# A change to a kernel

A Trainium2 kernel in raw Bass. Each change is traced through the code before it is run; then its result is given, and at the end why.

## The inputs

From the reference program:

~~~python
D_MODEL = 1024
BATCH = 1
SEQ = 128
DEPTH = 1
DEC_BATCH = 1
DEC_SEQ = 1024
PAST_LEN = 128
GRID_W = 64
GLA_HEADS = 4
GLA_KEY = D_MODEL // 2
GLA_VAL = D_MODEL
GLA_DK = GLA_KEY // GLA_HEADS
GLA_DV = GLA_VAL // GLA_HEADS
GATE_RANK = 16
GLA_TAU = 16.0
GLA_CHUNK = 64
S5_WIDTH = D_MODEL
S5_GROUP = 16
S5_GROUPS = S5_WIDTH // S5_GROUP
S5_STATE = 64
S5_CHUNK = 128
LRU_WIDTH = 3 * D_MODEL // 2
LRU_BLOCK = 128
LRU_BLOCKS = LRU_WIDTH // LRU_BLOCK
LRU_CONV = 4
LRU_C = 8.0
MLP_HIDDEN = 4 * D_MODEL
ALPHA = (2.0 * DEPTH) ** 0.25
BETA = (8.0 * DEPTH) ** -0.25
IN_WIDTHS = (GLA_KEY, GLA_KEY, GLA_VAL, GLA_VAL, 2 * GATE_RANK, S5_WIDTH, LRU_WIDTH, LRU_WIDTH, 3 * D_MODEL)
IN_COLS = sum(IN_WIDTHS)
kernel_name = "hybrid_gla_s5_rglru_flow_step"
F32 = jnp.float32
~~~

The reference program's inputs, by name, type and shape:

~~~text
x_prompt: float32 [1, 128, 1024]
x_sample: float32 [1, 1024, 1024]
state_gla: float32 [1, 1, 2, 4, 128, 256]
state_s5_re: float32 [1, 1, 2, 64, 64]
state_s5_im: float32 [1, 1, 2, 64, 64]
state_lru: float32 [1, 1, 2, 1536]
c: float32 [1, 1024]
c_ctx: float32 [1024]
w_ada: float32 [1, 1024, 6144]
b_ada: float32 [1, 6144]
w_in: float32 [1, 1024, 10272]
gla_w_gate: float32 [1, 2, 16, 512]
gla_b_gate: float32 [1, 2, 512]
gla_norm_g: float32 [1, 1024]
s5_lam_re: float32 [1, 2, 64, 64]
s5_lam_im: float32 [1, 2, 64, 64]
s5_log_step: float32 [1, 2, 64]
s5_b_re: float32 [1, 64, 64, 16]
s5_b_im: float32 [1, 64, 64, 16]
s5_c_re: float32 [1, 64, 16, 64]
s5_c_im: float32 [1, 64, 16, 64]
s5_d: float32 [1, 1024]
s5_w_glu: float32 [1, 1024, 1024]
lru_conv_w: float32 [1, 4, 1536]
lru_conv_b: float32 [1, 1536]
lru_w_a: float32 [1, 2, 12, 128, 128]
lru_b_a: float32 [1, 2, 1536]
lru_w_i: float32 [1, 2, 12, 128, 128]
lru_b_i: float32 [1, 2, 1536]
lru_lam: float32 [1, 2, 1536]
w_br_gla: float32 [1, 1024, 1024]
w_br_s5: float32 [1, 1024, 1024]
w_br_lru: float32 [1, 1536, 1024]
w_out: float32 [1, 1024, 1024]
ln1_g: float32 [1, 1024]
ln1_b: float32 [1, 1024]
ln2_g: float32 [1, 1024]
ln2_b: float32 [1, 1024]
w_mlp_in: float32 [1, 1024, 4096]
w_mlp_out: float32 [1, 4096, 1024]
~~~

## The kernel

This version passes the check below. Parts that the changes do not touch are left out, as marked.

~~~python
from contextlib import ExitStack
import numpy as np
import concourse.bass as bass
from concourse import mybir
F32 = mybir.dt.float32
F32R = mybir.dt.float32r
I32 = mybir.dt.int32
ALU = mybir.AluOpType
ACT = mybir.ActivationFunctionType
P = 128
D = 1024
KD = D // P
TC = 128
TS = 1024
T = TC + TS
NB = 3
BW = T // NB
# ... lines 18 to 21 left out
HEADS = 4
DK = 128
# ... lines 24 to 28 left out
LBLK = 12
CONV = 4
LRU_C = 8.0
NMOD1 = 2 * KD
# ... lines 33 to 35 left out
LXS = TC + 5
XCW = LXW - CONV + 1
XCS = LXS - LXC
GROUPS = 64
S5P = 64
S5I = 16
SCH = 8
NCH = T // SCH
# ... lines 44 to 46 left out
HG = 4
NHG = HID // P // HG
UW = 1024
# ... lines 50 to 60 left out
    def __init__(self, eng, sem, i=0, per=0):
        self.eng, self.sem, self.base, self.per, self.n = eng, sem, i * per, per, 0
    def mark(self, ins):
        ins.then_inc(self.sem, 1)
        self.n += 1
# ... lines 66 to 80 left out
class Early:
    COLS = 4 * T + HEADS * DK + 4 * HEADS + NPAIR + T // 2 + 2 * UW
    def __init__(self, nc, ctx):
        def sb(name, shape, dt=F32):
            return ctx.enter_context(nc.sbuf_tensor(name, shape, dt))
        self.glr, self.q = sb("glr", [P, T]), sb("q", [P, T])
        self.wgate = sb("wgate", [P, HEADS, DK])
        self.params = sb("gla_params", [P, HEADS, 4])
        self.qd, self.ki = sb("qd0", [P, T]), sb("ki0", [P, T])
# ... lines 90 to 95 stand in the diff
        self.zero = ctx.enter_context(nc.sbuf_tensor("zero", [P, 1], F32))[:, 0:1]
        self.psum = ctx.enter_context(nc.psum_tensor("bank", [P, 8 * 512], F32))
        self.bank = [self.psum[:, i * 512:(i + 1) * 512] for i in range(8)]
        self.stage, self.sems = 1, []
    def weight_buffers(self, ctx):
        self.raw, self.hi, self.lo = ([ctx.enter_context(self.nc.sbuf_tensor(f"w{self.stage}_{part}{s}", [P, UW], dt)) for s in range(2)]
                                      for part, dt in (("raw", F32), ("hi", F32R), ("lo", F32R)))
    def sem(self, name):
        self.sems.append(self.nc.alloc_semaphore(name=f"stage{self.stage}_{name}"))
        return self.sems[-1]
    def end_stage(self):
        self.nc.clear_and_free_semaphores(self.sems)
        self.nc.all_engine_barrier()
        self.stage, self.sems = self.stage + 1, []
def low_parts(pool, lo, raw, hi):
    for x in range(0, UW, UW // 4):
        part = slice(x, x + UW // 4)
        ins = pool.tensor_tensor(lo[:, part], raw[:, part], hi[:, part].bitcast(F32), ALU.subtract)
    return ins
class Stream:
    def __init__(self, core, name):
        self.core = core
        self.raw, self.hi, self.lo = [r[:] for r in core.raw], core.hi, core.lo
        self.raw_in = [core.sem(f"{name}_raw_in{s}") for s in range(2)]
        self.hi_done = core.sem(f"{name}_hi_done")
        self.split_done = core.sem(f"{name}_split_done")
        self.proj_done = core.sem(f"{name}_proj_done")
        self.bank_free = [core.sem(f"{name}_bank_free{s}") for s in range(2)]
# ... lines 124 to 128 left out
    def load(self, sync, u, par, src, width=UW):
        sync.wait_ge(self.split_done, u + 1)
        sync.dma_start(self.raw[par][:, 0:width], src).then_inc(self.raw_in[par], 16)
    def split(self, pool, u, par, q, groups_before, width=UW, used=None):
        pool.wait_ge(self.raw_in[par], 16 * q + 16)
        if used is None:
            pool.wait_ge(self.proj_done, groups_before + PROJ0)
        else:
            pool.wait_ge(used[0], used[1])
        w = slice(0, width)
        pool.tensor_tensor(self.hi[par][:, w], self.raw[par][:, w], self.core.zero.to_broadcast([P, width]),
                           ALU.add).then_inc(self.hi_done, 1)
        pool.wait_ge(self.hi_done, u + 1)
        pool.tensor_tensor(self.lo[par][:, w], self.raw[par][:, w], self.hi[par][:, w].bitcast(F32),
                           ALU.subtract).then_inc(self.split_done, 1)
# ... lines 144 to 151 left out
    def project(self, pe, u, par, q, rhi, rlo, set_=None, nk=KD, k0=0, wait_split=True, start=True, stop=True,
                free=None):
# ... lines 154 to 168 left out
def modulate_and_lru(core, hhi, hlo, mod, lctx, gctx):
    nc, dram = core.nc, core.dram
    with ExitStack() as ctx:
        ctx.callback(core.end_stage)
        def sb(name, shape, dt=F32):
            return ctx.enter_context(nc.sbuf_tensor(name, shape, dt))
        def sem(name):
            return core.sem(name)
        NSR, NSC = 4, 5
        S = Stream(core, "lru")
        with ExitStack() as early:
            def tmp_sb(name, shape):
                return early.enter_context(nc.sbuf_tensor(name, shape, F32))
# ... lines 182 to 184 left out
            crow = tmp_sb("crow", [P, 2, D])
# ... lines 186 to 190 left out
        s5_lam = lctx.enter_context(nc.sbuf_tensor("lam", [P, 3, GROUPS], F32))
# ... lines 192 to 198 left out
        it = [sb(f"it{d}", [P, T]) for d in range(2)]
# ... lines 200 to 210 left out
        bada = sb("bada", [P, NMOD1])
# ... lines 212 to 225 left out
        cvec_in, small_in, crow_in, silu_done, row_used, col_used, pos_done, h_done, hi_done, lo_done = (
            sem(n) for n in ("cvec_in", "small_in", "crow_in", "silu_done", "row_used", "col_used", "pos_done", "h_done", "hi_done",
                             "lo_done"))
# ... lines 229 to 254 left out
                def load_row(m):
                    if m >= NSR:
                        sync.wait_ge(row_used, 2 * (m - NSR + 1))
                    sync.dma_start(wrow[m % NSR][:], dram["w_ada_rows"][m]).then_inc(wrow_in[m % NSR], 16)
# ... lines 259 to 678 left out
def gla(core, hhi, hlo, pre, lam):
    nc, dram = core.nc, core.dram
    with ExitStack() as ctx:
        ctx.callback(core.end_stage)
        def sb(name, shape, dt=F32):
            return ctx.enter_context(nc.sbuf_tensor(name, shape, dt))
        def sem(name):
            return core.sem(name)
        S = Stream(core, "gla")
# ... lines 688 to 721 left out
        y_out = [sem(f"y_out{b}") for b in range(NB)]
# ... lines 723 to 726 left out
        LAST = HEADS - 1
# ... lines 728 to 733 left out
        SLOT = [0, 1, 0, 2, 1]
# ... lines 735 to 807 left out
        def last_use(u):
            kind, h, w = UNITS[u]
            if kind == "v":
                key = ("value", h, 0, NPAIR - 1)
                return AT_STEP[key], item_mm, ITEM[key] + 1
            n = FIRST_BAND[UNITS[u]] + NB - 1
            return AT_STEP[n] if n >= PRE_BANDS else BEFORE, band_mm, n + 1
        USED = {u: last_use(max(x for x in range(u) if SLOT[x] == SLOT[u])) for u in range(5, len(SLOT))}
        USED[4] = (BEFORE, band_mm, FIRST_BAND["q", 0, 0] + NB)
# ... lines 817 to 837 left out
        with nc.Block() as block:
# ... lines 839 to 850 left out
                def load(u):
                    src = dram["gla_units"][u] if u < len(UNITS) else dram["s5_units"][u - len(UNITS)]
                    S.load(sync, u, u % 2, src)
# ... lines 854 to 1124 left out
            def _(dve):
# ... lines 1126 to 1296 left out
                normalise(LAST, 2)
                resonate(LAST, 4)
                resonate(LAST, 5)
G4 = 4
# ... lines 1301 to 1307 stand in the diff
        def sb(name, shape, dt=F32):
            return ctx.enter_context(nc.sbuf_tensor(name, shape, dt))
        def sem(name):
            return core.sem(name)
        H1, H2 = slice(0, S5P), slice(S5P, P)
        UNITS_U, UNITS_G = KD, 3 * KD
        UNITS = UNITS_U + UNITS_G
        BANDS_U = NB * UNITS_U
        LEAD = 8
        HELD = 2
        LAST = NBT
        RESET = (NCC, NCS)
        S = Stream(core, "s5")
        S.raw, S.hi, S.lo = S.raw[::-1], S.hi[::-1], S.lo[::-1]
# ... lines 1322 to 1328 left out
        fins = sb("s5_fins", [P, 2, GROUPS])
# ... lines 1330 to 1333 left out
        with ExitStack() as early:
            def tmp_sb(name, shape):
                return early.enter_context(nc.sbuf_tensor(name, shape, F32))
# ... lines 1337 to 1373 left out
        yb = [sb(f"yb{s}", [P, G4, NCH]) for s in range(2)]
        kst = [sb(f"kst{s}", [32, G4, KW]) for s in range(2)]
# ... lines 1376 to 1394 stand in the diff
            return bank[:, :, 0:2 * NCH].rearrange("p b (g c) -> p b g c", c=NCH)
# ... lines 1396 to 1419 left out
        with nc.Block() as block:
            @block.sync
            def _(sync):
# ... lines 1423 to 1485 left out
                for n in range(LAST + 1):
                    for u in units_from(n):
                        load_unit(u)
                    if n + 1 < NBT:
# ... lines 1490 to 1492 left out
                        if n >= 1:
                            sync.wait_ge(rot_done, n)
                        load_tab(n + 1)
                    if n < NBT:
                        sync.wait_ge(item_free, K_ITEM[n] + 1)
                        kd = dram["kd"][n * G4:(n + 1) * G4].rearrange("g j d i -> j g (d i)")
                        ks = kst[n % 2]
                        sync.dma_start(kd[:, :, SCH * S5I:(2 * SCH - 1) * S5I],
# ... lines 1501 to 1507 stand in the diff
                            dst = dram["y_d"][m * G4 * S5I:(m + 1) * G4 * S5I].rearrange("(g i) t c -> i g t c", i=S5I)[:, :, t, :]
                            sync.dma_start(dst, yb[m % 2][t * S5I:(t + 1) * S5I]).then_inc(y_out[m % 2], 16)
                    if n < NBT:
                        sync.wait_ge(kd_out, 32 * n + 32)
                        if n >= 2:
                            sync.wait_ge(item_done, Y_ITEM[n - 2] + 1 + 1)
# ... lines 1514 to 1524 stand in the diff
                st = Chain(pool, pool_s)
                def input_weights(n):
                    gs = slice(n * G4, (n + 1) * G4)
# ... lines 1528 to 1554 left out
                for n in range(LAST + 1):
# ... lines 1556 to 1559 left out
                    if n + 2 < NBT:
# ... lines 1561 to 1566 stand in the diff
                    u, b = divmod(n, NB)
                    par = u % 2
                    if b == 0:
                        pe.wait_ge(S.split_done, u + 3)
# ... lines 1571 to 1573 left out
                    cols = slice(b * BW, (b + 1) * BW)
# ... lines 1575 to 1579 left out
                    mm.then_inc(band_done, 1)
# ... lines 1581 to 1665 left out
            def _(act):
# ... lines 1667 to 1776 left out
                for n in range(LAST + 1):
                    for b in bands(n, 0):
                        evac_gate(b)
                    if n + 1 < NBT:
                        evac_t(n + 1)
                    for b in bands(n, 1):
# ... lines 1783 to 1788 stand in the diff
                            b_blocks(n + 1)
                    for b in bands(n, 2):
                        evac_gate(b)
                    if n + 1 < NBT:
                        decay(n + 1)
                    if n:
# ... lines 1795 to 1800 stand in the diff
                TT, TS_, STT = dve.tensor_tensor, dve.tensor_scalar, dve.scalar_tensor_tensor
                M, A_, SB = ALU.mult, ALU.add, ALU.subtract
                re, im = lam[:, 0, :], lam[:, 1, :]
# ... lines 1804 to 1964 left out
                def states(n):
# ... lines 1966 to 1985 left out
                    dve.sem_inc(scan_done, 1)
# ... lines 1987 to 1997 left out
                    dve.sem_inc(rot_done, 1)
                for n in range(NBT):
                    if n == 1:
# ... lines 2001 to 2024 stand in the diff
        crow, wrow = scr[:, 0:2 * D], scr[:, 2 * D:3 * D]
        junk = core.psum[:, 6 * 512:8 * 512]
        NLATE = 6 * KD - NMOD1
        dot, bada = sb("mrg_dot", [P, NLATE, 2]), sb("mrg_bada", [P, NLATE])
        crow_in, crow_silu, row_in, row_used, bada_in = (
            sem(n) for n in ("crow_in", "crow_silu", "row_in", "row_used", "bada_in"))
# ... lines 2031 to 2035 left out
        gt = [sb(f"gt{s}", [P, T]) for s in range(2)]
        (used, filled, hi_f, glu_done, dve_s, merged_done) = (
            sem(n) for n in ("used", "filled", "hi_f", "glu_done", "dve_s", "merged_done"))
        yin_in = [sem(f"yin_in{s}") for s in range(4)]
        y_out = [sem(f"y_out{s}") for s in range(2)]
        gt_in = [sem(f"gt_in{s}") for s in range(2)]
# ... lines 2042 to 2053 left out
        (ln_in, const_done, vis_mm, act_free, dve_free, mixed, pos_added, xs_done, mean_mm, cent_done, sq_done, qs_done, var_mm,
         rs_done, xh_done, t_done, h_hi, lo_done, xa_done, ahi_done, alo_done, out_done, sum_s, y_stored) = (
            sem(n) for n in ("ln_in", "const_done", "vis_mm", "act_free", "dve_free", "mixed", "pos_added", "xs_done", "mean_mm",
                             "cent_done", "sq_done", "qs_done", "var_mm", "rs_done", "xh_done", "t_done", "h_hi", "lo_done",
# ... lines 2058 to 2063 stand in the diff
        U0 = UNIT[OUT]
        OUT_UNITS = [(4, 0), (5, 1), (0, 2), (1, 3), (2, 4), (3, 5), (6, 0), (7, 1), (4, 0), (5, 1), (6, 0), (7, 1)]
        M0 = U0 + len(OUT_UNITS)
        UG = 2 * HG
        END = M0 + UG * NHG
        SLOT = {U0 + n: slot for n, (_, slot) in enumerate(OUT_UNITS)}
# ... lines 2070 to 2075 left out
        for b, order in enumerate(OUT_ORDER):
# ... lines 2077 to 2102 left out
        for u in range(M0 - 4, END):
            before = [w for w in range(U0, u) if SLOT[w] == SLOT[u]]
# ... lines 2105 to 2110 left out
        def source(u):
            if u < M0:
                return dram["w_out"][OUT_UNITS[u - U0][0]]
            return dram["mlp_units"][u - M0]
        def band_cols(b):
            return slice(b * BW, (b + 1) * BW)
# ... lines 2117 to 2159 stand in the diff
                lo, hi = (x.rearrange("p (c t) -> p c t", t=SCH) for x in (lo, hi))
            dve.tensor_tensor(lo, src, hi, ALU.subtract).then_inc(filled, 1)
        with nc.Block() as block:
            @block.sync
# ... lines 2164 to 2172 stand in the diff
                def lru_units(m):
# ... lines 2174 to 2205 stand in the diff
                    sync.wait_ge(filled, FILL[OUT] + m + 1)
                    sync.dma_start(x1[:, m, :], dram["x_t"][m]).then_inc(x_in[m], 16)
                load(U0)
                load(U0 + 1)
# ... lines 2210 to 2229 left out
                def store_y(b, k0, k1):
                    sync.dma_start(dram["y"].rearrange("k p t -> p k t")[:, k0:k1, band_cols(b)],
                                   x1[:, k0:k1, band_cols(b)]).then_inc(y_stored, 16)
# ... lines 2233 to 2240 left out
                sync.wait_ge(last_done, 2)
                store_y(NB - 1, KD - 2, KD)
                sync.wait_ge(y_stored, 32 * NB + 16)
            @block.gpsimd
            def _(pool):
# ... lines 2246 to 2263 stand in the diff
                for u in range(U0, END):
                    pool.wait_ge(S.hi_done, u + 1)
                    pool.tensor_tensor(WLO[SLOT[u]], S.raw[u % 2], WHI[SLOT[u]].bitcast(F32),
                                       ALU.subtract).then_inc(S.split_done, 1)
                for n in range(TAIL, len(VISITS)):
# ... lines 2269 to 2273 left out
                    if m == 1:
                        ins = pool.tensor_tensor(xs, x1[:, 0, band_cols(b)], xk, ALU.add)
                    elif m:
                        pool.wait_ge(tail_sum, (KD - 2) * b + m - 1)
                        ins = pool.tensor_tensor(xs, xs, xk, ALU.add)
                    if m:
                        ins.then_inc(tail_sum, 1)
            @block.tensor
            def _(pe):
# ... lines 2283 to 2372 left out
                mean(2 * NB - 1, NB - 1)
# ... lines 2374 to 2399 stand in the diff
                    for b in range(NB):
# ... lines 2401 to 2419 stand in the diff
                        act.wait_ge(used, USED0 + USED[OUT] - (8 if u == U0 else 0))
                    else:
                        before = [w for w in range(U0, u) if SLOT[w] == SLOT[u]]
                        done = LAST_USE[before[-1]] if before else AT["in", NHG - 1, HG - 1, NB - 1]
                        act.wait_ge(vis_mm, done + 1)
                    act.activation(WHI[SLOT[u]], S.raw[u % 2], ACT.Copy).then_inc(S.hi_done, 1)
# ... lines 2426 to 2468 left out
                def high(b, ks):
                    for k in ks:
# ... lines 2471 to 2474 left out
                        ins.then_inc(t_done, 1)
                    for k in ks:
                        act.wait_ge(t_done, KD * b + k + 1)
                        act.activation(yhi[:, k, band_cols(b)], sq[:, k, :], ACT.Copy).then_inc(h_hi, 1)
# ... lines 2479 to 2486 left out
                for m in range(KD):
                    if m == KD - 1:
                        unit_hi(U0)
                        unit_hi(U0 + 1)
# ... lines 2491 to 2497 stand in the diff
                unit_hi(U0 + 3)
# ... lines 2499 to 2544 left out
                    final(NB - 1, k)
# ... lines 2546 to 2568 stand in the diff
                    dve.wait_ge(row_in, 16 * a + 16)
                    for c in range(2):
                        dve.scalar_tensor_tensor(junk, wrow, 1.0, crow[:, c * D:(c + 1) * D], ALU.mult, ALU.mult,
                                                 accum_out=dot[:, a, c:c + 1]).then_inc(row_used, 1)
                        dve.wait_ge(row_used, 2 * a + c + 1)
                def modulation():
                    dve.wait_ge(bada_in, 16)
                    st(dve.tensor_tensor(mod[:, NMOD1:6 * KD, :], dot[:], bada[:].unsqueeze(2).to_broadcast([P, NLATE, 2]), ALU.add))
                    st(dve.tensor_scalar(mod[:, 4 * KD:5 * KD, :], mod[:, 4 * KD:5 * KD, :], 1.0, None, ALU.add))
                def norm_vectors():
# ... lines 2579 to 2583 left out
                    st(dve.tensor_tensor(bmod, bmod, mod[:, 3 * KD:4 * KD, :], ALU.add))
                    dve.sem_inc(ln_made, 1)
                def gated(ph, m):
# ... lines 2587 to 2593 stand in the diff
                        if ph == LRU:
                            ins = dve.tensor_tensor(dst, bk, g, ALU.mult)
                            ins.then_inc(S.bank_free[par], 1)
                        else:
                            st(dve.tensor_tensor(g, bk, g, ALU.mult))
                            dve.tensor_tensor(dst, dst, g, ALU.add).then_inc(S.bank_free[par], 1)
                    dve.wait_ge(S.bank_free[par], 3 * (4 * ph + m // 2) + 6)
# ... lines 2601 to 2631 stand in the diff
                def add_grid(n):
# ... lines 2633 to 2762 left out
                for k in range(KD - 2, KD):
                    dve.wait_ge(xh_done, KD * (2 * NB - 1) + k + 1)
                    xk = x1[:, k, band_cols(NB - 1)]
                    dve.tensor_scalar(xk, xk, lnp[:, 2, k:k + 1], lnp[:, 3, k:k + 1], ALU.mult, ALU.add).then_inc(last_done, 1)
def build(nc, dram):
# ... lines 2768 to 2773 stand in the diff
            core.weight_buffers(hctx)
            with ExitStack() as lctx:
# ... lines 2776 to 2785 stand in the diff
def tables():
    quarter = D // 4
# ... lines 2788 to 2796 left out
def layout(a):
    f = {n: np.asarray(v) for n, v in a.items()}
    cols = np.cumsum((0, 512, 512, 1024, 1024, 32, 1024, 1536, 1536, 3072))
    w_in = f["w_in"][0]
    part = [w_in[:, cols[n]:cols[n + 1]] for n in range(9)]
    q, k, v, r, glr, u, lx, ly, gates = part
# ... lines 2803 to 2845 left out
    for i in range(S5I):
        skip[:, i, :, i] = f["s5_d"][0].reshape(GROUPS * S5I // P, P // S5I, S5I)[:, :, i].T
# ... lines 2848 to 2857 stand in the diff
        return np.ascontiguousarray(vec.reshape(KD, P).T)
# ... lines 2859 to 2874 left out
    arrays, dram = {}, {}
    for name, a in layout(inputs).items():
        arrays[f"in_{name}"] = a
        dram[name] = nc.dram_tensor(f"in_{name}", a.shape, mybir.dt.from_np(a.dtype), kind="ExternalInput").ap()
    for name, shape in SCRATCH.items():
        dram[name] = nc.dram_tensor(f"mid_{name}", shape, F32, kind="Internal").ap()
    for name, shape in OUTPUTS.items():
        dram[name] = nc.dram_tensor(f"out_{name}", shape, F32, kind="ExternalOutput").ap()
# ... lines 2883 to 2889 left out
~~~

## The check

Each version is built for the chip and then run in the instruction-level simulator with its race detector on. The run must end, and the outputs must be finite and agree with the reference within bounds. A version can fail by a data race, a semaphore race, a deadlock, NaN or inf, wrong values, a read of memory that it has not written, or a refusal by the build. The simulator fills memory that was never written with NaN and refuses most reads of bytes that still belong to an earlier tile.

## Change 1, to the kernel above

~~~diff
--- before.py
+++ after.py
@@ -90,6 +90,26 @@
         self.mids = sb("mids0", [P, NPAIR])
         self.run = sb("run", [P, T], mybir.dt.bfloat16)
         self.hi, self.lo = sb("gla_hi", [P, UW], F32R), sb("gla_lo", [P, UW], F32R)
+class Merge:
+    LEAD = 2
+    def __init__(self, nc, ctx):
+        def sb(name, shape, dt=F32):
+            return ctx.enter_context(nc.sbuf_tensor(name, shape, dt))
+        self.nc = nc
+        self.x1 = sb("x1", [P, KD, T])
+        self.raw, self.hi, self.lo = ([sb(f"mw_{part}{s}", [P, UW], dt) for s in range(2)]
+                                      for part, dt in (("raw", F32), ("hi", F32R), ("lo", F32R)))
+        self.y = sb("mrg_y", [P, LBLK, 2, T], F32R)
+        self.cols = KD * T + 6 * UW + 2 * LBLK * T
+        self.yb = None
+    def alloc_sems(self):
+        def sem(name):
+            return self.nc.alloc_semaphore(name=f"lead_{name}")
+        self.y_out = [sem(f"y_out{s}") for s in range(2)]
+        self.y_in = [sem(f"y_in{k}") for k in range(KD)]
+        self.w_in = [sem(f"w_in{s}") for s in range(2)]
+        self.w_hi, self.w_lo, self.y_hi, self.y_lo = (sem(n) for n in ("w_hi", "w_lo", "y_hi", "y_lo"))
+        self.sems = self.y_out + self.y_in + self.w_in + [self.w_hi, self.w_lo, self.y_hi, self.y_lo]
 class Core:
     def __init__(self, nc, ctx, dram):
         self.nc, self.ctx, self.dram = nc, ctx, dram
@@ -1301,7 +1321,7 @@
 NBT = GROUPS // G4
 LAGS = SCH + 1
 KW = SCH * S5I
-def s5_and_gates(core, hhi, hlo, lam):
+def s5_and_gates(core, hhi, hlo, lam, merge):
     nc, dram = core.nc, core.dram
     with ExitStack() as ctx:
         ctx.callback(core.end_stage)
@@ -1376,19 +1396,22 @@
         v = sb("s5v", [P, 2, G4, NCH])
         (p_in, act_p, trig, dve_s, pw_done, pq_done, bb_done, lag_mm, lag_done, lag_out, tab_done, tab_in0, tab_in1,
          band_done, band_free, item_done, item_free, w_done, w_free, wt_done, ca_done, pool_s, coef_done, bblk_done,
-         scan_done, rot_done, fin_s, hn_done, kd_out, y_out0, y_out1, fin_out, const_done) = (
+         scan_done, rot_done, fin_s, hn_done, kd_out, fin_out, const_done) = (
             sem(n) for n in (
                 "p_in", "act_p", "trig", "dve_s", "pw_done", "pq_done", "bb_done", "lag_mm", "lag_done", "lag_out",
                 "tab_done", "tab_in0", "tab_in1", "band_done", "band_free", "item_done", "item_free", "w_done", "w_free",
                 "wt_done", "ca_done", "pool_s", "coef_done", "bblk_done", "scan_done", "rot_done", "fin_s", "hn_done",
-                "kd_out", "y_out0", "y_out1", "fin_out", "const_done"))
+                "kd_out", "fin_out", "const_done"))
         blk_clear = sem("blk_clear")
         tab_out = [sem(f"tab_out{s}") for s in range(2)]
         ub_in = [sem(f"ub_in{s}") for s in range(3)]
         wia_in = [sem(f"wia_in{s}") for s in range(2)]
         u_st = [sem(f"u_st{s}") for s in range(2)]
         gate_out = [sem(f"s5_gate_out{s}") for s in range(2)]
-        tab_in, y_out = [tab_in0, tab_in1], [y_out0, y_out1]
+        tab_in = [tab_in0, tab_in1]
+        merge.alloc_sems()
+        y_out, merge.yb = merge.y_out, yb[(NBT - 1) % 2]
+        GATED = 3 + BANDS_U + NB * UNITS_G
         bank_r = core.psum[:, 4 * 512:6 * 512].rearrange("p (b x) -> p b x", b=2)
         bank_i = core.psum[:, 6 * 512:8 * 512].rearrange("p (b x) -> p b x", b=2)
         def w_view(bank):
@@ -1501,7 +1524,17 @@
                                        ks[0:S5I, :, 0:(SCH - 1) * S5I]).then_inc(kd_out, 16)
                         sync.dma_start(kd[:, :, 0:(SCH - 1) * S5I],
                                        ks[S5I:2 * S5I, :, S5I:SCH * S5I]).then_inc(kd_out, 16)
-                    if n:
+                    if n == LAST:
+                        sync.wait_ge(band_done, GATED)
+                        def lead_tile(k):
+                            sync.dma_start(merge.x1[:, k, :], dram["y_lru"][k + 1]).then_inc(merge.y_in[k], 16)
+                        sync.dma_start(merge.raw[0][:], dram["w_br_lru"][0][:, 0:UW]).then_inc(merge.w_in[0], 16)
+                        for k in range(3):
+                            lead_tile(k)
+                        sync.dma_start(merge.raw[1][:, 0:4 * P], dram["w_br_lru"][0][:, UW:UW + 4 * P]).then_inc(merge.w_in[1], 16)
+                        for k in range(3, KD):
+                            lead_tile(k)
+                    elif n:
                         sync.wait_ge(item_free, Y_ITEM[n - 1] + 1 + 1)
                         m = n - 1
                         for t in range(SCH):
@@ -1514,11 +1547,8 @@
                         for s in range(SCH):
                             d0 = (SCH - 1 - s) * S5I
                             sync.dma_start(wias[n % 2][s * S5I:(s + 1) * S5I], kd[:, :, d0:d0 + P]).then_inc(wia_in[n % 2], 16)
-                sync.wait_ge(fin_s, 2 * NBT)
-                sync.dma_start(dram["new_s5"], fins[:]).then_inc(fin_out, 16)
                 sync.wait_ge(fin_out, 16)
                 for s in range(2):
-                    sync.wait_ge(y_out[s], 128 * (NBT // 2))
                     sync.wait_ge(gate_out[s], 16 * (UNITS_G // 2))
             @block.gpsimd
             def _(pool):
@@ -1561,6 +1591,11 @@
                         input_weights(n + 2)
                     splits(bands(n, 2))
                     splits(bands(n, 3))
+                pool.wait_ge(merge.w_hi, 1)
+                low_parts(pool, merge.lo[0], merge.raw[0], merge.hi[0]).then_inc(merge.w_lo, 1)
+                pool.wait_ge(merge.w_hi, 2)
+                pool.tensor_tensor(merge.lo[1][:, 0:4 * P], merge.raw[1][:, 0:4 * P], merge.hi[1][:, 0:4 * P].bitcast(F32),
+                                   ALU.subtract).then_inc(merge.w_lo, 1)
             @block.tensor
             def _(pe):
                 def band(n):
@@ -1783,6 +1818,13 @@
                         evac_gate(b)
                     if n:
                         resets(n - 1)
+                    if n == LAST:
+                        act.wait_ge(fin_s, 2 * NBT)
+                        act.dma_start(dram["new_s5"], fins[:]).then_inc(fin_out, 16)
+                        act.wait_ge(merge.w_in[0], 16)
+                        act.activation(merge.hi[0][:], merge.raw[0][:], ACT.Copy).then_inc(merge.w_hi, 1)
+                        act.wait_ge(merge.y_in[0], 16)
+                        act.activation(merge.y[:, 0, 0, :], merge.x1[:, 0, :], ACT.Copy).then_inc(merge.y_hi, 1)
                     if n < NBT:
                         evac_k(n)
                         if n + 1 < NBT:
@@ -1795,6 +1837,11 @@
                         evac_y(n - 1)
                     for b in bands(n, 3):
                         evac_gate(b)
+                for k in range(1, Merge.LEAD):
+                    act.wait_ge(merge.y_in[k], 16)
+                    act.activation(merge.y[:, k, 0, :], merge.x1[:, k, :], ACT.Copy).then_inc(merge.y_hi, 1)
+                act.wait_ge(merge.w_in[1], 16)
+                act.activation(merge.hi[1][:, 0:4 * P], merge.raw[1][:, 0:4 * P], ACT.Copy).then_inc(merge.w_hi, 1)
             @block.vector
             def _(dve):
                 st = Chain(dve, dve_s)
@@ -2001,24 +2048,29 @@
                         dve.wait_ge(const_done, 1)
                     output_weights(n)
                     states(n)
-def merge_and_mlp(core, mod, x1):
+                for k in range(Merge.LEAD):
+                    dve.wait_ge(merge.y_hi, k + 1)
+                    dve.tensor_tensor(merge.y[:, k, 1, :], merge.x1[:, k, :], merge.y[:, k, 0, :].bitcast(F32),
+                                      ALU.subtract).then_inc(merge.y_lo, 1)
+def merge_and_mlp(core, mod, merge):
     nc, dram = core.nc, core.dram
     with ExitStack() as ctx:
         ctx.callback(core.end_stage)
+        core.sems += merge.sems
         def sb(name, shape, dt=F32):
             return ctx.enter_context(nc.sbuf_tensor(name, shape, dt))
         def sem(name):
             return core.sem(name)
         USED0 = 9
-        GLU, LRU, GLA_, S5_, OUT = range(5)
-        ORDER = [list(range(8)), [8, 9, 10, 11, 0, 1, 2, 3, 4, 5, 6, 7], [8, 9, 10, 11, 0, 1, 2, 3],
-                 [4, 5, 6, 7, 8, 9, 10, 11], list(range(8))]
-        USED = [0, 64, 160, 224, 288]
-        FILL = [0, 8, 20, 28, 36]
-        UNIT = [0, 8, 24, 32, 40]
+        LRU, GLU, GLA_, S5_, OUT = range(5)
+        ORDER = [list(range(12)), list(range(8)), [8, 9, 10, 11, 0, 1, 2, 3], [4, 5, 6, 7, 8, 9, 10, 11], list(range(8))]
+        USED = [0, 96, 160, 224, 288]
+        FILL = [0, 12, 20, 28, 36]
+        UNIT = [0, 16, 24, 32, 40]
+        x1 = merge.x1
+        core.raw, core.hi, core.lo = merge.raw, merge.hi, merge.lo
         S = Stream(core, "mrg")
-        yhi = sb("yhi", [P, LBLK, T], F32R)
-        ylo = sb("ylo", [P, LBLK, T], F32R)
+        yhi, ylo = merge.y[:, :, 0, :], merge.y[:, :, 1, :]
         yin_mem = sb("yin", [P, 4 * T])
         yin = [yin_mem[:, s * T:(s + 1) * T] for s in range(4)]
         scr = sb("mrg_scr", [P, 3 * D])
@@ -2058,6 +2110,8 @@
                              "xa_done", "ahi_done", "alo_done", "out_done", "sum_s", "y_stored"))
         sd_s, ln_made, tail_sum, last_done = sem("sd_s"), sem("ln_made"), sem("tail_sum"), sem("last_done")
         x_in = [sem(f"x_in{m}") for m in range(KD)]
+        GATED = {LRU: 0, GLA_: 1, S5_: 2}
+        WEIGHTS = {GLU: "w_glu", GLA_: "w_br_gla", S5_: "w_br_s5"}
         WHI = [S.hi[0][:], S.hi[1][:]] + [yhi[:, n, 0:UW] for n in (8, 9, 10, 11, 0, 1)]
         WLO = [S.lo[0][:], S.lo[1][:]] + [ylo[:, n, 0:UW] for n in (8, 9, 10, 11, 0, 1)]
         OUT_ORDER = [[4, 5, 0, 1, 2, 3, 6, 7], [6, 7, 0, 1, 2, 3, 4, 5], [4, 5, 0, 1, 6, 7, 2, 3]]
@@ -2117,43 +2171,48 @@
         def parts(b):
             return [(0, 0, TC), (1, TC, BW)] if b == 0 else [(1, b * BW, (b + 1) * BW)]
         loads = []
-        for ph, name, off in ((LRU, "y_lru", 1), (GLA_, "y_gla", 2), (S5_, "y_s5", 0)):
+        for ph, name, off in ((LRU, "y_lru", 1), (GLU, "y_d", 0), (GLA_, "y_gla", 2), (S5_, "y_s5", 0)):
             for k, slot in enumerate(ORDER[ph]):
-                tile = slot if ph == LRU else k
-                loads.append((name, tile + off, slot))
+                loads.append((name, k + off, slot))
         def last_use(ph, slot):
             k = len(ORDER[ph])
             return USED0 + USED[ph] + 7 * k + ORDER[ph].index(slot) + 1
-        free_at = ([None] * 4 + [last_use(GLU, s) for s in range(8)] + [last_use(LRU, s) for s in (8, 9, 10, 11, 0, 1, 2, 3)]
-                   + [last_use(LRU, s) for s in (4, 5, 6, 7)] + [last_use(GLA_, s) for s in (8, 9, 10, 11)])
+        free_at = ([None] * 12 + [last_use(LRU, s) for s in range(8)] + [last_use(LRU, s) for s in (8, 9, 10, 11)]
+                   + [last_use(GLU, s) for s in range(8)] + [last_use(GLA_, s) for s in (8, 9, 10, 11)])
+        def ring(f):
+            return f % 4, 16 * (f // 4 - 1)
         def turned(tile):
             return tile[:].rearrange("p (t c) -> p c t", t=SCH)
-        def issue(act, n):
-            if n < len(loads):
-                name, tile, _ = loads[n]
-                act.dma_start(yin[n % 4][:], dram[name][tile]).then_inc(yin_in[n % 4], 16)
-        def fill_act(act, n, src=None, slot=None, f=None):
+        def issue(act, f):
+            if f < len(loads):
+                name, tile, _ = loads[f]
+                src = dram[name][tile] if name != "y_d" else dram[name][tile * P:(tile + 1) * P].rearrange("p t c -> p (t c)")
+                if name == "y_s5":
+                    act.wait_ge(y_out[tile % 2], 16 * (tile // 2 + 1))
+                act.dma_start(yin[f % 4][:], src).then_inc(yin_in[f % 4], 16)
+        def raw_tile(f):
+            if f < KD:
+                return x1[:, f, :]
+            return turned(yin[f % 4]) if loads[f][0] == "y_d" else yin[f % 4][:]
+        def fill_act(act, f, src=None, slot=None):
             if src is None:
-                _, _, slot = loads[n]
-                f = n + 8
-                if 1 <= n < 4:
-                    act.wait_ge(filled, f)
-                    issue(act, n + 3)
-                elif n >= 6:
+                src, slot = raw_tile(f), loads[f][2]
+                if f >= 14:
                     act.wait_ge(filled, f - 1)
-                    issue(act, n + 2)
-                act.wait_ge(yin_in[n % 4], 16 * (KD // 4 + n // 4 + 1))
-                if free_at[n] is not None:
-                    act.wait_ge(used, free_at[n])
-                src = yin[n % 4][:]
+                    issue(act, f + 2)
+                if f < KD:
+                    act.wait_ge(merge.y_in[f], 16)
+                else:
+                    act.wait_ge(yin_in[f % 4], ring(f)[1])
+                if free_at[f] is not None:
+                    act.wait_ge(used, free_at[f])
             dst = yhi[:, slot, :]
             if len(src.shape) == 3:
                 dst = dst.rearrange("p (c t) -> p c t", t=SCH)
             act.activation(dst, src, ACT.Copy).then_inc(hi_f, 1)
-        def fill_dve(dve, n, src=None, slot=None, f=None):
+        def fill_dve(dve, f, src=None, slot=None):
             if src is None:
-                _, _, slot = loads[n]
-                f, src = n + 8, yin[n % 4][:]
+                src, slot = raw_tile(f), loads[f][2]
             dve.wait_ge(hi_f, f + 1)
             lo, hi = ylo[:, slot, :], yhi[:, slot, :].bitcast(F32)
             if len(src.shape) == 3:
@@ -2164,9 +2223,12 @@
             def _(sync):
                 S.prime(sync)
                 sync.sem_inc(used, USED0)
-                with sync.Fori(0, 4) as i:
-                    for j in range(2):
-                        S.load(sync, 2 * i + j, j, dram["w_glu"][bass.ds(2 * i + j, 1)].rearrange("a p n -> (a p) n"))
+                sync.sem_inc(S.split_done, 2)
+                sync.sem_inc(S.hi_done, 2)
+                sync.sem_inc(S.raw_in[0], 16)
+                sync.sem_inc(S.raw_in[1], 16)
+                sync.sem_inc(hi_f, Merge.LEAD)
+                sync.sem_inc(filled, Merge.LEAD)
                 def tile_of(src, idx, q, par):
                     sync.wait_ge(S.bank_free[par], 3 * q + 3)
                     sync.dma_start(gt[par][:], dram[src][bass.ds(idx, 1)].rearrange("a p n -> (a p) n")).then_inc(gt_in[par], 16)
@@ -2174,32 +2236,59 @@
                     w = dram["w_br_lru"][bass.ds(m, 1)].rearrange("a p n -> (a p) n")
                     S.load(sync, UNIT[LRU] + 2 * m, 0, w[:, 0:UW])
                     S.load(sync, UNIT[LRU] + 2 * m + 1, 1, w[:, UW:UW + 4 * P], 4 * P)
+                def tile_unit(ph, m, par):
+                    S.load(sync, UNIT[ph] + m, par, dram[WEIGHTS[ph]][bass.ds(m, 1)].rearrange("a p n -> (a p) n"))
                 def load_row(a, used_rows):
                     if used_rows is not None:
                         sync.wait_ge(row_used, used_rows)
                     sync.dma_start(wrow, dram["w_ada_rows"][bass.ds(NROW + a, 1)].rearrange("a p n -> (a p) n")).then_inc(row_in, 16)
-                lru_units(0)
+                for f in range(KD, LBLK):
+                    sync.dma_start(yin[f % 4][:], dram["y_lru"][f + 1]).then_inc(yin_in[f % 4], 16)
                 lru_units(1)
+                tile_of("gates", 2 * KD, 0, 0)
+                tile_of("gates", 2 * KD + 1, 0, 1)
+                last = NBT - 1
+                for t in range(SCH):
+                    dst = dram["y_d"][last * G4 * S5I:(last + 1) * G4 * S5I].rearrange("(g i) t c -> i g t c", i=S5I)[:, :, t, :]
+                    sync.dma_start(dst, merge.yb[t * S5I:(t + 1) * S5I]).then_inc(merge.y_out[last % 2], 16)
+                sync.dma_start(crow, dram["crow"].rearrange("c d -> (c d)").partition_broadcast(P)).then_inc(crow_in, 16)
+                sync.dma_start(bada[:], dram["bada"][:, NMOD1:6 * KD]).then_inc(bada_in, 16)
+                for m in range(2, 4):
+                    lru_units(m)
+                    tile_of("gates", 2 * KD + m, m // 2, m % 2)
+                load_row(0, None)
+                lru_units(4)
+                tile_of("gates", 2 * KD + 4, 2, 0)
+                for m in range(5, KD):
+                    lru_units(m)
+                    tile_of("gates", 2 * KD + m, m // 2, m % 2)
+                    for a in (2 * m - 9, 2 * m - 8):
+                        load_row(a, 2 * a)
+                for m in range(2):
+                    tile_unit(GLU, m, m)
+                load_row(7, 14)
+                for m in range(2, KD):
+                    tile_unit(GLU, m, m % 2)
+                    load_row(6 + m, 12 + 2 * m)
+                for m in range(2):
+                    tile_unit(GLA_, m, m)
+                    load_row(14 + m, 28 + 2 * m)
                 for s in range(2):
                     sync.wait_ge(y_out[s], 16 * (KD // 2))
-                tile_of("gates", 2 * KD, 4, 0)
-                load_row(0, None)
-                tile_of("gates", 2 * KD + 1, 4, 1)
-                load_row(1, 2)
-                load_row(2, 4)
+                for m in range(2):
+                    tile_of("gates", m, 4 * GLA_, m)
+                load_row(16, 32)
+                load_row(17, 34)
                 with sync.Fori(1, 4) as i:
                     for j in range(2):
-                        lru_units(2 * i + j)
-                        tile_of("gates", 2 * KD + 2 * i + j, 4 + i, j)
-                        for x in range(2):
-                            load_row(4 * i + 2 * j + x - 1, 8 * i + 4 * j + 2 * x - 2)
-                load_row(2 * KD - 1, 4 * KD - 2)
-                for ph, w, src, t0, a0 in ((GLA_, "w_br_gla", "gates", 0, 2 * KD), (S5_, "w_br_s5", "gates", KD, 3 * KD)):
-                    with sync.Fori(0, 4) as i:
-                        for j in range(2):
-                            S.load(sync, UNIT[ph] + 2 * i + j, j, dram[w][bass.ds(2 * i + j, 1)].rearrange("a p n -> (a p) n"))
-                            tile_of(src, t0 + 2 * i + j, 4 * ph + i, j)
-                            load_row(a0 + 2 * i + j, 2 * a0 + 4 * i + 2 * j)
+                        tile_unit(GLA_, 2 * i + j, j)
+                        tile_of("gates", 2 * i + j, 4 * GLA_ + i, j)
+                        load_row(2 * KD + 2 * i + j, 4 * KD + 4 * i + 2 * j)
+                with sync.Fori(0, 4) as i:
+                    for j in range(2):
+                        tile_unit(S5_, 2 * i + j, j)
+                        tile_of("gates", KD + 2 * i + j, 4 * S5_ + i, j)
+                        load_row(3 * KD + 2 * i + j, 6 * KD + 4 * i + 2 * j)
                 def load(u):
                     S.load(sync, u, u % 2, source(u))
                 def load_x(m):
@@ -2246,18 +2335,13 @@
                 pool.memset(eps[:], LN_EPS).then_inc(const_done, 1)
                 def split(u, par, q, used_at, width=UW):
                     S.split(pool, u, par, q, None, width, (used, used_at + USED0))
-                with pool.Fori(0, 4) as i:
-                    for j in range(2):
-                        split(2 * i + j, j, i, 16 * i + 8 * j - 8)
-                with pool.Fori(0, 4) as i:
-                    for j in range(2):
-                        before = USED[LRU] + 24 * i + 12 * j
-                        split(UNIT[LRU] + 4 * i + 2 * j, 0, 4 + 2 * i + j, before - 4)
-                        split(UNIT[LRU] + 4 * i + 2 * j + 1, 1, 4 + 2 * i + j, before, 4 * P)
-                for ph in (GLA_, S5_):
+                for m in range(1, KD):
+                    split(UNIT[LRU] + 2 * m, 0, m, 12 * m - 4)
+                    split(UNIT[LRU] + 2 * m + 1, 1, m, 12 * m, 4 * P)
+                for ph in (GLU, GLA_, S5_):
                     with pool.Fori(0, 4) as i:
                         for j in range(2):
-                            extra = 4 if ph == GLA_ and j == 0 else 0
+                            extra = 4 if ph == GLU and j == 0 else 0
                             split(UNIT[ph] + 2 * i + j, j, UNIT[ph] // 2 + i, USED[ph] + 16 * i + 8 * j - 8 + extra)
                 pool.wait_ge(row_used, 2 * NLATE)
                 pool.memset(ones, 1.0 / D).then_inc(const_done, 1)
@@ -2374,26 +2458,20 @@
                 variance(2 * NB - 1)
             @block.scalar
             def _(act):
-                def issue_s5(k):
-                    act.dma_start(yin[k % 4][:], dram["y_d"][k * P:(k + 1) * P].rearrange("p t c -> p (t c)")).then_inc(yin_in[k % 4], 16)
-                for k in range(4):
-                    issue_s5(k)
-                act.dma_start(crow, dram["crow"].rearrange("c d -> (c d)").partition_broadcast(P)).then_inc(crow_in, 16)
-                act.dma_start(bada[:], dram["bada"][:, NMOD1:6 * KD]).then_inc(bada_in, 16)
-                for k in range(KD):
-                    if k >= 2 and k + 2 < KD:
-                        act.wait_ge(filled, k - 1)
-                        issue_s5(k + 2)
-                    act.wait_ge(yin_in[k % 4], 16 * (k // 4 + 1))
-                    fill_act(act, None, turned(yin[k % 4]), k, k)
+                for f in range(Merge.LEAD, LBLK):
+                    fill_act(act, f)
+                for s in range(2):
+                    act.wait_ge(merge.y_out[s], 128 * (NBT // 2))
+                for f in range(12, 16):
+                    act.wait_ge(filled, f - 3)
+                    issue(act, f)
                 act.wait_ge(crow_in, 16)
                 act.activation(crow, crow, ACT.Silu).then_inc(crow_silu, 1)
-                for n in range(4):
-                    act.wait_ge(filled, n + 5)
-                    issue(act, n)
+                for f in range(12, 20):
+                    fill_act(act, f)
                 for m in range(KD):
                     if m < 2:
-                        act.wait_ge(filled, KD)
+                        act.wait_ge(S.bank_free[m], 3 + 12 * GLU)
                     else:
                         act.wait_ge(y_out[m % 2], 16 * (m // 2))
                     act.wait_ge(used, USED0 + USED[GLU] + 8 * (m + 1))
@@ -2401,19 +2479,14 @@
                         act.activation(gt[m % 2][:, b * BW:(b + 1) * BW], core.bank[3 * (m % 2) + b][:, 0:BW],
                                        ACT.Sigmoid).then_inc(S.bank_free[m % 2], 1)
                     if m < 4:
-                        fill_act(act, m)
-                    if m == 4:
-                        act.wait_ge(filled, KD + 4)
-                        issue(act, 7)
+                        fill_act(act, 20 + m)
                     if m == KD - 1:
-                        for n in range(4, 9):
-                            fill_act(act, n)
+                        for f in range(24, 28):
+                            fill_act(act, f)
                     act.wait_ge(glu_done, m + 1)
                     act.dma_start(dram["y_s5"][m], gt[m % 2][:]).then_inc(y_out[m % 2], 16)
-                for n in range(9, 12):
-                    fill_act(act, n)
-                for n in range(12, 28):
-                    fill_act(act, n)
+                for f in range(28, 36):
+                    fill_act(act, f)
                 def unit_hi(u):
                     act.wait_ge(S.raw_in[u % 2], 16 * (u // 2) + 16)
                     if u < U0 + 6:
@@ -2491,7 +2564,7 @@
                     act.wait_ge(merged_done, m + 1)
                     if m >= 4:
                         act.wait_ge(used, last_use(S5_, m))
-                    fill_act(act, None, x1[:, m, :], m, FILL[OUT] + m)
+                    fill_act(act, FILL[OUT] + m, x1[:, m, :], m)
                 act.wait_ge(const_done, 2)
                 act.wait_ge(filled, FILL[OUT])
                 unit_hi(U0 + 2)
@@ -2546,23 +2619,8 @@
             @block.vector
             def _(dve):
                 st = Chain(dve, dve_s)
-                for k in range(KD):
-                    dve.wait_ge(yin_in[k % 4], 16 * (k // 4 + 1))
-                    fill_dve(dve, None, turned(yin[k % 4]), k, k)
-                for m in range(KD):
-                    if m == KD - 1:
-                        for n in range(4, 8):
-                            fill_dve(dve, n)
-                    dve.wait_ge(S.bank_free[m % 2], 3 * (m // 2) + 6)
-                    gm = gt[m % 2][:]
-                    tmp = x1[:, m % 2, :]
-                    st(dve.tensor_tensor(tmp, yhi[:, m, :].bitcast(F32), ylo[:, m, :].bitcast(F32), ALU.add))
-                    dve.tensor_tensor(gm, gm, tmp, ALU.mult).then_inc(glu_done, 1)
-                    dve.wait_ge(glu_done, m + 1)
-                    if m < 4:
-                        fill_dve(dve, m)
-                for n in range(8, 12):
-                    fill_dve(dve, n)
+                for f in range(Merge.LEAD, LBLK):
+                    fill_dve(dve, f)
                 def dots(a):
                     if a == 0:
                         dve.wait_ge(crow_silu, 1)
@@ -2587,7 +2645,7 @@
                     k = len(ORDER[ph])
                     par = m % 2
                     dve.wait_ge(used, USED0 + USED[ph] + k * (m + 1))
-                    dve.wait_ge(gt_in[par], 16 * (4 * (ph - 1) + m // 2 + 1))
+                    dve.wait_ge(gt_in[par], 16 * (4 * GATED[ph] + m // 2 + 1))
                     for b in range(NB):
                         cols = slice(b * BW, (b + 1) * BW)
                         bk, dst, g = core.bank[3 * par + b][:, 0:BW], x1[:, m, cols], gt[par][:, cols]
@@ -2601,31 +2659,48 @@
                     if ph == S5_:
                         dve.sem_inc(merged_done, 1)
                 for m in range(KD):
-                    dots(2 * m)
-                    dots(2 * m + 1)
+                    if m >= 4:
+                        dots(2 * m - 8)
+                        dots(2 * m - 7)
                     if m == KD - 1:
-                        for n in range(12, 20):
-                            fill_dve(dve, n)
+                        for f in range(12, 20):
+                            fill_dve(dve, f)
                     gated(LRU, m)
+                for m in range(KD):
+                    dots(KD + m)
+                    if m == KD - 1:
+                        for f in range(24, 28):
+                            fill_dve(dve, f)
+                    dve.wait_ge(S.bank_free[m % 2], 12 * GLU + 3 * (m // 2) + 6)
+                    for b in range(NB):
+                        gm, tmp = gt[m % 2][:, band_cols(b)], core.bank[6 + b % 2][:, 0:BW]
+                        st(dve.tensor_tensor(tmp, yhi[:, m, band_cols(b)].bitcast(F32), ylo[:, m, band_cols(b)].bitcast(F32), ALU.add))
+                        ins = dve.tensor_tensor(gm, gm, tmp, ALU.mult)
+                        if b < NB - 1:
+                            st.mark(ins)
+                    ins.then_inc(glu_done, 1)
+                    dve.wait_ge(glu_done, m + 1)
+                    if m < 4:
+                        fill_dve(dve, 20 + m)
+                for f in range(28, 32):
+                    fill_dve(dve, f)
                 for m in range(KD):
                     dots(2 * KD + m)
                     if m == KD - 1:
-                        for n in range(24, 28):
-                            fill_dve(dve, n)
+                        for f in range(32, 36):
+                            fill_dve(dve, f)
                     gated(GLA_, m)
-                    if m < 4:
-                        fill_dve(dve, 20 + m)
                 for m in range(KD):
                     dots(3 * KD + m)
                     if m == KD - 1:
                         modulation()
                     gated(S5_, m)
                     if m < 4:
-                        fill_dve(dve, None, x1[:, m, :], m, FILL[OUT] + m)
+                        fill_dve(dve, FILL[OUT] + m, x1[:, m, :], m)
                     if m == KD - 2:
                         for n in range(4, KD - 1):
-                            fill_dve(dve, None, x1[:, n, :], n, FILL[OUT] + n)
-                fill_dve(dve, None, x1[:, KD - 1, :], KD - 1, FILL[OUT] + KD - 1)
+                            fill_dve(dve, FILL[OUT] + n, x1[:, n, :], n)
+                fill_dve(dve, FILL[OUT] + KD - 1, x1[:, KD - 1, :], KD - 1)
                 norm_vectors()
                 dve.wait_ge(pos_in, 32)
                 su = Chain(dve, sum_s)
@@ -2768,6 +2843,8 @@
     with ExitStack() as ctx:
         core = Core(nc, ctx, dram)
         mod = ctx.enter_context(nc.sbuf_tensor("mod", [P, 6 * KD, 2], F32))
+        with ExitStack() as over:
+            merge = Merge(nc, over)
         with ExitStack() as hctx:
             hhi = hctx.enter_context(nc.sbuf_tensor("hhi", [P, KD, T], F32R))
             hlo = hctx.enter_context(nc.sbuf_tensor("hlo", [P, KD, T], F32R))
@@ -2776,10 +2853,9 @@
                 with ExitStack() as gctx:
                     pre, lam = modulate_and_lru(core, hhi, hlo, mod, lctx, gctx)
                     gla(core, hhi, hlo, pre, lam)
-                s5_and_gates(core, hhi, hlo, lam)
-        x1 = ctx.enter_context(nc.sbuf_tensor("x1", [P, KD, T], F32))
-        core.weight_buffers(ctx)
-        merge_and_mlp(core, mod, x1)
+                s5_and_gates(core, hhi, hlo, lam, merge)
+        ctx.enter_context(nc.sbuf_tensor("merge_hold", [P, merge.cols], F32))
+        merge_and_mlp(core, mod, merge)
 def units(w, tiles):
     k, m = w.shape
     return np.ascontiguousarray(w.reshape(k // P, P, m // P, P).transpose(2, 1, 0, 3)).reshape(m // P, P, k)[tiles]
@@ -2848,10 +2924,7 @@
     out["s5_skip"] = skip.reshape(P, GROUPS * S5I // P, S5I)
     st = np.stack([f["state_s5_re"][0, 0], f["state_s5_im"][0, 0]])
     out["s5_init"] = np.ascontiguousarray(st.transpose(1, 3, 0, 2)).reshape(P, 2, GROUPS)
-    order = [LBLK - HG + k for k in range(HG)] + list(range(LBLK - HG))
-    w = f["w_br_lru"][0].reshape(LBLK, P, D)[order].reshape(LBLK * P, D)
-    out["w_br_lru"] = units(w, slice(None))
-    for name in ("w_br_gla", "w_br_s5", "w_out"):
+    for name in ("w_br_lru", "w_br_gla", "w_br_s5", "w_out"):
         out[name] = units(f[name][0], slice(None))
     out["w_glu"] = units(f["s5_w_glu"][0], slice(None))
     def columns(vec):
~~~

### Trace

1. Hunks in order.
 - New class `Merge`: `x1`, `mw_raw/hi/lo`, `mrg_y`, plus `lead_*` semaphores that outlive the s5 stage.
 - s5 signature, and semaphores: `y_out` moves to `merge`; `merge.yb = yb[(NBT-1)%2]`; `GATED`.
 - s5 sync at `n == LAST`: the last y store is replaced by loads of `x1` and `mw_raw`. `new_s5` moves to ACT.
 - s5 Pool, ACT and DVE: splits of LRU unit 0 and tiles 0 and 1.
 - merge stage: LRU comes before GLU, with new `USED/FILL/UNIT/free_at/ring`. Sync gives credits, stores the last `yb`, then loads `crow`, `bada` and rows. Pool, ACT and DVE are reordered, with GLU `tmp` in banks 6 and 7.
 - `build`: `over` is closed at once, and `merge_hold` takes its place later. `layout`: `w_br_lru` in natural order.

2. Layout, in columns of 4 bytes after `mod` (96) and `zero` (1). `x1` is 0..9216, `mw_*` 9216..15360, and `mrg_y` 15360..43008. In the s5 stage hhi is 0..9216, hlo 9216..18432, and core weights 18432..24576, with `lam` above. The early writes touch x1, mw, and y tiles 0 and 1 (15360..19968). They cover hhi, hlo and part of core.raw. Sync first does `wait_ge(band_done, GATED)`, with 3+24+72 = 99. All 96 bands then have been multiplied, so hhi, hlo and raw have been read. Whether `band_done` starts at 3 is in left-out lines.

3. Can ACT at LAST block the bands it waits for? It waits for `w_in[0]`, hence for every band, before `evac_gate` of `bands(n, 3)`. How many bands that holds is left out, so this remains open.

4. Credits. `S.load` waits `split_done >= u+1` and PE `u+3`, so prime is 2; with `sem_inc(S.split_done, 2)` it is 4. Loads of u=2 (3) and u=3 (4) pass. `raw_in` starts at 16, and split m=1 with q=1 needs 32. GLU q=8 needs 144: one credit plus m=1..7 is 8 increments (128), then unit 16 gives 144. Consistent.

5. Split hazards. LRU m=1 waits 12-4=8 uses for hi[0] and 12 for hi[1]. GLU unit 16 waits 96-8+4=92, the eighth use of m=7 (84+8). Unit 17 waits 96. GLA follows an eight-tile phase, so no extra is needed.

6. Fills. `free_at` has 12+8+4+8+4 = 36 entries: f12..19 after LRU slots 0..7, f20..23 after LRU 8..11, f24..31 after GLU 0..7, f32..35 after GLA 8..11. That matches ORDER. Ring: f=8 waits 16, f=12 waits 32. `issue(12)` waits filled 9, so f=8 has been read. At f=14 `filled >= 13` frees the slot for 16. DVE's read of yhi[0..3] in GLU ends before f24..27, since ACT has passed `glu_done` 7.

7. Rows. DVE consumes 0,1 at LRU m=4, up to 6,7 at m=7. Sync loads 0 after m=3, then 1,2 at m=5, 3,4 at m=6, 5,6 at m=7, then 7. `tile_of` m=7 needs gated(5), whose rows 2 and 3 are present. Row 15 is loaded after GLA unit 1, which needs 144 uses, that is GLU m=5, and it comes before dots(15) at GLU m=7. No cycle.

8. gt and banks. ACT waits `bank_free` 3+12=15 before Sigmoid into gt; GLA tiles wait 3*8+3=27, and `GATED[GLA_]=1` gives `gt_in` 80. `tmp` in bank 6 for b=2 follows b=0's read through `st.mark` and the wait of the next `st`. Junk writes are closed by `row_used`. Each multiply has one PSUM tensor input. Sound. PE's phase loop is left out.

9. y_d totals: 8 items x 128 = 1024 on each slot, with item 15 stored in merge. ACT waits both before loading y_d. Counts agree.

10. Where does `merge.yb` live while merge runs? Nothing holds it: `merge_hold` covers 43008 columns, and the stage then allocates over the rest. yb[1] has 4*144 = 576 columns. The s5 allocations after it are kst (2*512) and s5v (1152), 2176 columns. With 208 KiB usable per partition (the Trainium skill's SBUF page), 53248 columns, yb[1] ends at or below 51072.

11. Merge side, with the 97 leading columns: y ends at 43105, yin 47713, crow 49761, wrow 50785, dot and bada 50881, then gt0 and gt1 (2304) to at least 53185. At most 63 columns remain for hidden buffers. So yb[1] overlaps at least one of the y tiles, yin, crow, wrow, dot/bada or gt, given stack allocation; its exact base is in left-out lines.

12. Which of these are ordered after the yb store? y tiles 2..11 are filled by ACT with only `y_in` or `yin_in` waits. yin is loaded before the store, and gt too. If yb[1] lies in any of them, ACT or a DMA overwrites it unsynchronised. The remaining place is crow/wrow/dot/bada. There sync issues the eight stores from `merge.yb`, then at once `sync.dma_start(crow, ...)` and the bada load, and later `load_row(0, None)`. None waits for `merge.y_out`; only ACT waits for it.

13. Does one queue close it? The Trainium skill's DMA page says nothing orders DMAs across the 16 engines, and the ordering an author has is the completion semaphore. The stores read 16 partitions each while crow is a 128-partition write, so their shares need not sit on the same engines. The crow write can reach yb before it is read. Moving crow behind the stores suggests that this overlap was meant to be covered by issue order.

14. Forecast. The counters and fills checked hold; open are the band count and bands(LAST, 3). The riskiest access is the late read of `merge.yb`, whose bytes are reassigned. A data race on those bytes is expected first; a pass remains possible if the checker accepts same-queue order or the hidden layout spares yb.

Verdict before the run: it fails with a data race (chance of passing: 42 in 100).

### Result

The version failed with a semaphore race.

~~~text
SemaphoreRace: DVE (I-24602) waits for semaphore $115 stage4_hi_f >= 3, which can be met by Activation (I-23334) (incremented it to 1), Activation (I-23336) (incremented it to 2), SP (I-16023) (incremented it to 4) and also by Activation (I-23334) (incremented it to 1), Activation (I-23336) (incremented it to 2), Activation (I-23338) (incremented it to 5): on hardware the wait may pass after either.
~~~

## Trying a fix

DVE waits for `hi_f >= 3` in `fill_dve` for f=2. The credit `sync.sem_inc(hi_f, Merge.LEAD)`, added by the change, comes from SP, while ACT adds one per `fill_act`. ACT's first fills need only `merge.y_in`, so no edge orders them against SP. With ACT at 1 and 2, SP's credit gives 4 and meets the wait; without the credit, ACT's third fill, I-23338, gives 3 and meets it too (the printed 5 counts the credit landed before it). The wait may thus pass after either. `sync.sem_inc(filled, Merge.LEAD)` has the same slip against DVE's increments. A repair can order each credit before the real counts. Giving it on the engine that makes those counts does so without another semaphore. The `split_done`, `hi_done` and `raw_in` credits precede the SP loads on which Pool's later counts depend.

~~~diff
--- before.py
+++ after.py
@@ -2228,6 +2228,4 @@
                 sync.sem_inc(S.raw_in[0], 16)
                 sync.sem_inc(S.raw_in[1], 16)
-                sync.sem_inc(hi_f, Merge.LEAD)
-                sync.sem_inc(filled, Merge.LEAD)
                 def tile_of(src, idx, q, par):
                     sync.wait_ge(S.bank_free[par], 3 * q + 3)
@@ -2459,4 +2457,5 @@
             @block.scalar
             def _(act):
+                act.sem_inc(hi_f, Merge.LEAD)
                 for f in range(Merge.LEAD, LBLK):
                     fill_act(act, f)
@@ -2620,4 +2619,5 @@
             def _(dve):
                 st = Chain(dve, dve_s)
+                dve.sem_inc(filled, Merge.LEAD)
                 for f in range(Merge.LEAD, LBLK):
                     fill_dve(dve, f)
~~~

Each credit now precedes its engine's own increments in program order, so `hi_f >= 3` always means the credit of 2 plus the fill of f=2, and the totals on `hi_f` and `filled` are unchanged. No wait is added, so no new deadlock is expected. The main doubt is a fault hidden so far: step 12's reuse of `merge.yb` by `crow`, where the eight stores are not waited for, and the left-out PE loop. Chance of passing: 62 in 100.

The patched version passed the check.

The pass confirms that the order of the `hi_f` credit was what the check refused. By the code a chip, on which the patched version was not run, reads the same bytes either way, so the patch only quiets the check. That `filled` "has the same slip" is not shown: ACT's first wait on it follows `yin_in` loads behind the credit, PE's waits are left out, and its move was not tested alone.

## Why change 1 failed

The rule is the checker's, for a wait for at least a count: an increment it did not count is safe when ordered after the wait or after the increments it counted. Against a count of ACT's fills alone, SP's credit was neither. Before the change no credit fed `hi_f`. Through this wait a chip reads no wrong bytes: the credit is 2, so `f + 1` always includes the fill of f, and a late credit only delays DVE.

The trace in hindsight. Step 4, "Credits", examined `split_done` and `raw_in` and ended "Consistent". It skipped the credits on `hi_f` and `filled`, and it tested totals, not which engines supply them. Step 6 checked ring and slot numbers but not `dve.wait_ge(hi_f, f + 1)` at f=2. Setting 3 = 2 + 1 beside 3 = 1 + 1 + 1 would have shown two ways to meet it. Step 14 lists only the band count and `bands(LAST, 3)` as open, and so leaves out the order of these two credits.

Steps 10 to 13 forecast a race of the `merge.yb` stores with a later writer of their bytes, the `crow`, `bada` and row loads among them. The column sums recount correctly, but they bound the base of `yb[1]` only from above, so the overlap with those buffers was not shown. The patched version keeps these lines and passed, so the check did not object to them. Issue order on one queue does not by itself order DMAs across engines.

To carry over. When a change seeds a semaphore with a credit from one engine while another engine increments it, take each wait and ask whether it can be met without the credit. If so, the check accepts the credit where it is ordered before those increments, as when the incrementing engine issues it first, or after the wait, or after the increments that met it.
